# A change to a kernel

A Trainium2 kernel in raw Bass for eight cores. Each change is traced through the code before it is run; then its result is given, and at the end why.

## The inputs

From the reference program:

~~~python
D_MODEL = 2048
BATCH = 1
SEQ = 128
DEPTH = 1
DEC_BATCH = 1
DEC_SEQ = 512
PAST_LEN = 128
GRID_W = 64
D_A = 1024
H_B = 32
HEAD_DIM = 64
D_B = H_B * HEAD_DIM
LORA_W = 96
LORA_A = 96
LORA_G = 256
N_DIR = 2
PEER_HEADS = 8
N_KEYS = 128
N_EXPERTS = N_KEYS * N_KEYS
D_KEY = 256
HALF_KEY = D_KEY // 2
PEER_TOPK = 16
TOKEN_BLOCK = 128
RMS_EPS = 1e-6
GN_EPS = 64e-5
IN_WIDTHS = (D_A, D_A, D_A, D_B, D_B, D_B, LORA_W, LORA_W, LORA_A, LORA_A, LORA_G, D_MODEL, D_MODEL)
D_IN = 3 * D_A + 3 * D_B + 2 * LORA_W + 2 * LORA_A + LORA_G + 2 * D_MODEL
kernel_name = "hybrid_conv_rwkv7_peer_prefix_dit"
_drawn_inputs = setup_inputs
def setup_inputs(seed: int = 0) -> dict:
    key = jax.random.key(seed)
    ks = iter(jax.random.split(key, 32))
    nrm = lambda shape, s: jax.random.normal(next(ks), shape, jnp.float32) * s
    L = DEPTH
    return {
        "x_prompt": nrm((BATCH, SEQ, D_MODEL), 1.0),
        "x_sample": nrm((DEC_BATCH, DEC_SEQ, D_MODEL), 1.0),
        "state_rwkv": nrm((DEC_BATCH, L, N_DIR, H_B, HEAD_DIM, HEAD_DIM), 0.5),
        "c": nrm((DEC_BATCH, D_MODEL), 1.0),
        "c_ctx": nrm((D_MODEL,), 1.0),
        "w_ada": nrm((L, D_MODEL, 6 * D_MODEL), 0.5 * D_MODEL ** -0.5),
        "b_ada": nrm((L, 6 * D_MODEL), 0.01),
        "norm1_g": 1.0 + nrm((L, D_MODEL), 0.1),
        "norm2_g": 1.0 + nrm((L, D_MODEL), 0.1),
        "w_in": nrm((L, D_MODEL, D_IN), D_MODEL ** -0.5),
        "conv_w": nrm((L, 3, D_A), 0.5),
        "w_out_a": nrm((L, D_A, D_MODEL), D_A ** -0.5),
        "w0": nrm((L, N_DIR, D_B), 1.0),
        "w_up": nrm((L, N_DIR, LORA_W, D_B), 0.5 * LORA_W ** -0.5),
        "a0": nrm((L, N_DIR, D_B), 0.1),
        "a_up": nrm((L, N_DIR, LORA_A, D_B), 0.5 * LORA_A ** -0.5),
        "g_up": nrm((L, LORA_G, D_B), LORA_G ** -0.5),
        "k_k": 0.85 + nrm((L, D_B), 0.05),
        "k_a": 1.0 + nrm((L, D_B), 0.05),
        "r_k": nrm((L, H_B, HEAD_DIM), 0.1),
        "ln_g": 1.0 + nrm((L, D_B), 0.1),
        "ln_b": nrm((L, D_B), 0.01),
        "w_o": nrm((L, D_B, D_MODEL), D_B ** -0.5),
        "w_mix": nrm((L, D_MODEL, D_MODEL), D_MODEL ** -0.5),
        "w_q": nrm((L, D_MODEL, PEER_HEADS * D_KEY), D_MODEL ** -0.5),
        "sub_keys": nrm((L, 2, PEER_HEADS, N_KEYS, HALF_KEY), HALF_KEY ** -0.5),
        "u_tab": nrm((L, N_EXPERTS, D_MODEL), D_MODEL ** -0.5),
        "v_tab": nrm((L, N_EXPERTS, D_MODEL), 0.5),
        "final_g": 1.0 + nrm((D_MODEL,), 0.1),
    }
def setup_inputs(seed=0):
    import zlib
    import numpy as np
    out = dict(_drawn_inputs(seed))
    spreads = {}
    factors = {'state_rwkv': 8.0, 'b_ada': 2.871, 'k_k': 26.677, 'ln_g': 4.888, 'ln_b': 47.477}
    for name, (base, spread) in spreads.items():
        noise = np.random.default_rng([zlib.crc32(name.encode()), seed]).standard_normal(out[name].shape)
        drawn = base * np.exp(spread * noise) if base else spread * noise
        out[name] = __import__('jax').numpy.asarray(drawn.astype(out[name].dtype))
    for name, factor in factors.items():
        out[name] = (out[name] * factor).astype(out[name].dtype)
    return out
~~~

## The kernel

This version passes the check below. Parts that the changes do not touch are left out, as marked.

~~~python
from contextlib import ExitStack
import numpy as np
import concourse.bass as bass
from concourse import mybir
F32 = mybir.dt.float32
F32R = mybir.dt.float32r
U32 = mybir.dt.uint32
ALU = mybir.AluOpType
ACT = mybir.ActivationFunctionType
AX = mybir.AxisListType
P = 128
N_CORES = 8
# ... lines 13 to 20 left out
HEAD = 64
# ... lines 22 to 51 left out
UNITS = 2 * PAIRS
# ... lines 53 to 56 left out
class WeightStream:
# ... lines 58 to 66 left out
    def load(self, sync, r, slot):
        if r:
            sync.wait_ge(self.lo_done, 2 * r + slot - 1)
        sync.dma_start(self.raw[:, slot, :], self.dram[2 * r + slot]).then_inc(self.loaded[slot], 16)
    def split_hi(self, act, r, slot):
        act.wait_ge(self.loaded[slot], 16 * r + 16)
        if r:
            act.wait_ge(self.used, 2 * r + slot - 1)
        act.activation(self.hi[:, slot, :], self.raw[:, slot, :], ACT.Copy).then_inc(self.hi_done, 1)
    def split_lo(self, dve, r, slot):
        dve.wait_ge(self.hi_done, 2 * r + slot + 1)
        dve.tensor_tensor(self.lo[:, slot, :], self.raw[:, slot, :], self.hi[:, slot, :].bitcast(F32),
                          ALU.subtract).then_inc(self.lo_done, 1)
    def products(self, pe, r, slot, out, x_hi, x_lo, columns):
        pe.wait_ge(self.lo_done, 2 * r + slot + 1)
        for k in range(UK):
            w_hi = self.hi[:, slot, k * P:(k + 1) * P]
            w_lo = self.lo[:, slot, k * P:(k + 1) * P]
            for n, (w, x) in enumerate(((w_hi, x_hi), (w_hi, x_lo), (w_lo, x_hi))):
                for bank, t0, t1 in columns:
                    last = pe.matmul(out[:, bank, 0:t1 - t0], w, x[:, slot * UK + k, t0:t1],
                                     start=(slot == 0 and k == 0 and n == 0),
                                     stop=(slot == 1 and k == UK - 1 and n == 2))
# ... lines 90 to 96 left out
def modulation(nc, io, mod, cond_rows):
# ... lines 98 to 102 left out
    with ExitStack() as ctx:
        sb = lambda name, *shape: ctx.enter_context(nc.sbuf_tensor("m_" + name, [P, *shape], F32))
        sem = lambda name: nc.alloc_semaphore("m_" + name)
# ... lines 106 to 133 left out
        def _(act):
# ... lines 135 to 137 left out
            for i in range(N):
# ... lines 139 to 141 left out
                act.activation(sums[:, i % 2, :], ps[:, i % 2, :], ACT.Copy).then_inc(copied, 1)
# ... lines 143 to 187 left out
def norm(nc, io, name, x, gain, scale, shift, out_hi, out_lo, x_dram):
    with ExitStack() as ctx:
        sb = lambda n, *shape: ctx.enter_context(nc.sbuf_tensor(name + n, [P, *shape], F32))
        sem = lambda n: nc.alloc_semaphore(name + n)
# ... lines 192 to 207 left out
        def _(act):
# ... lines 209 to 217 left out
            for k in range(KT):
                act.wait_ge(shifted, 2 * (k + 1))
                act.activation(out_hi[:, k, :], out[:, k % 2, :], ACT.Copy).then_inc(hi_done, 1)
# ... lines 221 to 256 left out
def in_scan_order(kind):
    bank, first, end = kind[-1]
    n = NT if kind is ALL_COLUMNS else end - first
# ... lines 260 to 263 left out
def project(nc, io, name, dram, tiles, x_hi, x_lo, late=None):
    with ExitStack() as ctx:
        sem = lambda n: nc.alloc_semaphore(name + n)
# ... lines 267 to 282 left out
        def _(sync):
            if late:
                sync.dma_start(bias[:], io["b_ada"]).then_inc(bias_loaded, 16)
            for r in range(N):
                for slot in range(2):
                    ws.load(sync, r, slot)
# ... lines 289 to 294 left out
        def _(pe):
            for r in range(N):
                if r >= 2:
                    pe.wait_ge(copied, r - 1)
                for slot in range(2):
                    ws.products(pe, r, slot, ps[:, r % 2], x_hi, x_lo, tiles[r][1])
        @block.scalar
        def _(act):
            for slot in range(2):
                ws.split_hi(act, 0, slot)
            for r in range(N):
                if r + 1 < N:
                    for slot in range(2):
                        ws.split_hi(act, r + 1, slot)
# ... lines 309 to 326 left out
        def _(dve):
            for slot in range(2):
                ws.split_lo(dve, 0, slot)
            for r in range(N):
                for slot in range(2):
                    if r + 1 < N:
                        ws.split_lo(dve, r + 1, slot)
                    m = 2 * r + slot
# ... lines 335 to 342 left out
TOK = 64
NS, NCH = 7, 13
CH_OWN_A, CH_FA, CH_FB, CH_BA, CH_BB, CH_OWN_B = range(7, 13)
STEPS_IN_CHAIN = 7
K_B, K_K, K_V, K_A, K_W = range(5)
SLOT_F, SLOT_B, SLOT_OWN = range(3)
DIRS_OF = ((0, 1), (0, 1), (0, 1), (0, 1), (0,), (1,), (0, 1))
W_STACKS = ((0, 1, 2, 3), (4, 5, 6))
BATCHES = ((0, 1, 2, 3), (4, 5, 6))
LEVELS_DONE = 5
PT_INDEX = {**{c: c for c in range(STEPS_IN_CHAIN)}, CH_FB: 7, CH_BB: 8}
Q_INDEX = {**{c: c for c in range(STEPS_IN_CHAIN)}, CH_FA: 7, CH_FB: 8, CH_BA: 9, CH_BB: 10}
WITH_READ = ((CH_OWN_A, 0), (CH_FB, 1), (CH_BB, 2), (CH_OWN_B, 3))
OUT_SLOT = {CH_FA: SLOT_F, CH_FB: SLOT_F, CH_BA: SLOT_B, CH_BB: SLOT_B, CH_OWN_A: SLOT_OWN, CH_OWN_B: SLOT_OWN}
PREP_PE = ("w0", "w1", "a0", "a1", "sq0", "sq1", "cum00", "cum01", "cum10", "cum11")
PREP_ACT = ("square0", "square1", "sg0", "sg1", "aa0", "aa1", "log0", "log1", "root0", "root1",
# ... lines 359 to 364 stand in the diff
    return tuple(c for c in (2 * s, 2 * s + 1) if c < NCH)
def rwkv(nc, io, s_stored):
    W = UNITS * HEAD
    with ExitStack() as ctx:
        def sb(name, *shape, dt=F32):
            return ctx.enter_context(nc.sbuf_tensor("r_" + name, [P, *shape], dt))
        sem = lambda name: nc.alloc_semaphore("r_" + name)
        masks, causal = sb("masks", LEVELS_DONE + 1, TOK), sb("causal", 2, TOK)
# ... lines 373 to 380 left out
        sg = sb("sg", NS, W)
# ... lines 382 to 384 left out
        tok = sb("tok", NS, 5, W)
        ka, m = sb("ka", NS, UNITS, TOK), sb("m", NS, UNITS, TOK)
        brkr = sb("brkr", 3, 2, 2, PAIRS, TOK)
# ... lines 388 to 390 left out
        read_t, o_tok, bonus = sb("read_t", 4, PAIRS, TOK), sb("o_tok", 3, W), sb("bonus", 3, W)
# ... lines 392 to 396 left out
        bank = ctx.enter_context(nc.psum_tensor("r_bank", [P, 6, 512], F32))
        aux = ctx.enter_context(nc.psum_tensor("r_aux", [P, 2, 512], F32))
        CHAIN_BANK, O_BANKS, SEL_BANK = aux[:, 0], (aux[:, 1], aux[:, 0]), aux[:, 1]
# ... lines 400 to 407 left out
        ro_out, read_in, o_in = sem("ro_out"), sem("read_in"), sem("o_in")
# ... lines 409 to 414 left out
        after = lambda names, i, name: len(names) * i + names.index(name) + 1
# ... lines 416 to 420 left out
        half = lambda f: slice(f * TOK, (f + 1) * TOK)
        cols = lambda c: slice(c * TOK, (c + 1) * TOK)
        out_cols = lambda c: slice((c - CH_OWN_A) * TOK, (c - CH_OWN_A + 1) * TOK)
        unit = lambda p, h: slice(p * P + h * HEAD, p * P + (h + 1) * HEAD)
        q_of = lambda p, h: 2 * h + p
        both = lambda t: t.rearrange("p (a n) -> p a n", a=2)
        PH = ((0, 0), (0, 1), (1, 0), (1, 1))
        HALF_V = NV // 2
        aux_low = aux[:, :, 0:HALF_V]
        LOW_PARTS = ((0, HALF_V, (0, 1)), (HALF_V, 512, (0, 1)), (512, 640, (0,)), (640, 768, (1,)), (768, NV, (0, 1)))
        aux_place = lambda t0, t1: aux[:, t0 // HALF_V, t0 % HALF_V:t0 % HALF_V + t1 - t0]
        pq_first = lambda s: 4 if s % 2 == 0 else 2
        pq_bank = lambda s, f: bank[:, pq_first(s) + f]
        pq_pair = lambda s: bank[:, pq_first(s):pq_first(s) + 2]
        batch_stacks = lambda b: slice(BATCHES[b][0], BATCHES[b][-1] + 1)
        def pair_of(level, product, b):
            n = (4 * (level - 1) + 2 * product + b) % 3
            return bank[:, 2 * n:2 * n + 2].rearrange("p a n -> p (a n)")
        def in_pair(level, product, b):
            n = len(BATCHES[b]) * W
            return pair_of(level, product, b)[:, 0:n]
        def decay_low_pe(pe, i, n):
# ... lines 443 to 450 left out
            for s in W_STACKS[n]:
                rows = stack_rows(s)
                place = aux[0:rows, s % 4 // 2, (s % 2) * W:(s % 2 + 1) * W].rearrange("p (a n) -> p a n", a=PAIRS)
                for d in DIRS_OF[s]:
                    last = pe.matmul(place, low[:, 0, d, s * P:s * P + rows], up[:, :, d, :],
# ... lines 456 to 464 left out
        def squares_pe(pe, i, p):
            wait_act(pe, i, f"square{p}")
            wait_act(pe, i, "log0" if p else "aa1")
            for a in range(2):
                last = pe.matmul(aux[:, a, 0:HALF_V], head_ones[:], root(p)[:, a * HALF_V:(a + 1) * HALF_V],
                                 start=True, stop=True)
            last.then_inc(prep_pe, 1)
        def cumulate_pe(pe, i, p, n):
            wait_act(pe, i, "log1" if (p, n) == (0, 0) else f"em{p}0" if n else "em01")
            for s in W_STACKS[n]:
                for c in chunks_of(s):
                    f = c % 2
                    last = pe.matmul(aux[:, f, (s % 4) * P:(s % 4 + 1) * P], sg[half(f), s, p * P:(p + 1) * P], lm[half(f), :],
                                     start=True, stop=True)
            last.then_inc(prep_pe, 1)
        PREP_STEPS = (lambda pe, i: decay_low_pe(pe, i, 0), lambda pe, i: decay_low_pe(pe, i, 1),
# ... lines 481 to 484 left out
        def turn_pe(pe, i, s):
# ... lines 486 to 493 left out
            for k, src in enumerate((b_t, k_t, kv, a_t)):
                if s == NS - 1 and k < K_V:
                    continue
                for p in range(PAIRS):
                    of = src[:, p, 1, s * P:s * P + rows] if k == K_V else src[:, p, s * P:s * P + rows]
                    last = pe.transpose(bank[0:rows, k // 2, (k % 2) * W + p * P:(k % 2) * W + (p + 1) * P], of, ident[:])
            last.then_inc(t_out, 1)
        def products_pe(pe, i, s):
            if s:
                pe.wait_ge(set_in, NS * i + s)
                pe.wait_ge(m_in, NS * i + s)
            elif i:
# ... lines 506 to 512 stand in the diff
                        f = c % 2
                        pe.matmul(bank[half(f), 2 + h, p * TOK:(p + 1) * TOK], k_t[half(h), p, cols(c)], a_t[half(h), p, cols(c)],
                                  start=True, stop=True)
            for n, left in enumerate((b_t, k_t)):
                for p in range(PAIRS):
                    for h in range(2):
                        for c in chunks_of(s):
                            if c in OUT_SLOT:
# ... lines 521 to 523 left out
            for p in range(PAIRS):
                for h in range(2):
                    for c in chunks_of(s):
# ... lines 527 to 529 left out
        def first_w_pe(pe, i, n):
# ... lines 531 to 536 left out
            for s in (2 * n, 2 * n + 1):
                if s < NS:
                    for p, h in PH:
                        for c in chunks_of(s):
                            f, at = c % 2, (s % 2) * W + unit(p, h).start
                            last = pe.matmul(bank[half(f), 4 + n % 2, at:at + HEAD], ka[half(f), s, q_of(p, h), :],
                                             tok[half(f), s, K_V, unit(p, h)], start=True, stop=True)
            last.then_inc(w_out, 1)
        def bonus_pe(pe, i):
            pe.wait_ge(w_in, 4 * i + 3)
            for p in range(PAIRS):
                for rows, slot, t0, n in ((slice(0, P), SLOT_F, TOK, P), (slice(0, P), SLOT_B, 3 * TOK, P),
                                          (half(1), SLOT_OWN, 0, TOK), (half(0), SLOT_OWN, 5 * TOK, TOK)):
                    at = slot * UNITS + 2 * p
# ... lines 551 to 553 left out
        def inverse_pe(pe, i, prep):
            for level in range(1, LEVELS_DONE + 1):
                for b, stacks in enumerate(BATCHES):
                    done = 2 * (level - 1) + b
                    pe.wait_ge(x_ready, 10 * i + done + 1)
                    pe.wait_ge(ml_done, 10 * i + done + 1)
                    if level == 1:
                        pe.wait_ge(tok_in if b == 0 else set_in, NS * (i + 1))
                    for s in stacks:
                        for q in range(UNITS):
                            for f in range(len(chunks_of(s))):
                                at = ((s % 4) * UNITS + q) * TOK
# ... lines 566 to 572 stand in the diff
                        pe.wait_ge(bonus_in, i + 1)
                        pe.wait_ge(w_in, 4 * (i + 1))
                    pe.wait_ge(mx_in, 10 * i + done + 1)
                    for s in stacks:
                        for q in range(UNITS):
                            for f in range(len(chunks_of(s))):
                                at = ((s % 4) * UNITS + q) * TOK
# ... lines 580 to 586 stand in the diff
                pe.wait_ge(xt_ready, 12 * i + 11 + b)
            if s < 2:
                pe.wait_ge(w_in, 4 * (i + 1))
            else:
                pe.wait_ge(g_in, NS * i + s - 1)
            for p, h in PH:
                for c in chunks_of(s):
                    f = c % 2
                    place = bank[half(f), s % 2, :].rearrange("p (k n) -> p k n", k=2)[:, :, unit(p, h)]
                    last = pe.matmul(place, xt[half(f), s, q_of(p, h), :], tok[half(f), s, K_A:K_W + 1, unit(p, h)],
                                     start=True, stop=True)
            last.then_inc(g_out, 1)
        def carry_pe(pe, i, s):
# ... lines 600 to 610 left out
            tk = lambda f, k, p, h: tok[half(f), s, k, unit(p, h)]
            for p in range(PAIRS):
                for x_, h_ in ((0, 0), (1, 1), (0, 1), (1, 0)):
                    for c in chunks_of(s):
                        if c % 2 == x_ and c in PT_INDEX:
                            last = pe.matmul(pq_bank(s, x_)[half(h_), p * HEAD:(p + 1) * HEAD], tk(x_, K_A, p, h_), tk(x_, K_B, p, h_),
                                             start=True, stop=True)
                for left, right in ((K_B, K_W), (K_K, K_V)):
                    for x_, h_ in ((0, 0), (1, 1), (0, 1), (1, 0)):
                        for c in chunks_of(s):
                            if c % 2 == x_ and c in Q_INDEX:
                                last = pe.matmul(pq_bank(s, x_)[half(h_), P + p * HEAD:P + (p + 1) * HEAD],
                                                 tk(x_, left, p, h_), tk(x_, right, p, h_), start=(left == K_B), stop=(left == K_K))
            if s < NS - 1:
                last.then_inc(pq_out, 1)
            for c, n in WITH_READ:
                if c // 2 == s:
                    f = c % 2
                    for p, h in PH:
# ... lines 630 to 647 stand in the diff
                    for p, h in PH:
                        pe.matmul(CHAIN_BANK[half(h), (1 + d) * P + p * HEAD:(1 + d) * P + (p + 1) * HEAD],
                                  pt[half(h), PT_INDEX[at + 1], p, :], qs[half(h), Q_INDEX[at], p, :], start=True, stop=True)
            else:
                pe.wait_ge(step_in, STEPS_IN_CHAIN * i + c)
            for p, h in PH:
                last = pe.matmul(CHAIN_BANK[half(h), p * HEAD:(p + 1) * HEAD], pt[half(h), c, p, :], s_hat[half(h), c % 2, p, :],
                                 start=True, stop=True)
            last.then_inc(step_out, 1)
        def outputs_pe(pe, i):
# ... lines 658 to 660 left out
            state = {CH_OWN_A: lambda h, p: s_a[half(h), p, :], CH_OWN_B: lambda h, p: s_hat[half(h), STEPS_IN_CHAIN % 2, p, :],
                     CH_FB: lambda h, p: qs[half(h), Q_INDEX[CH_FA], p, :], CH_BB: lambda h, p: qs[half(h), Q_INDEX[CH_BA], p, :]}
            for p in range(PAIRS):
                for c, n in WITH_READ:
                    for h in range(2):
                        at = OUT_SLOT[c] * P + p * HEAD
# ... lines 667 to 669 left out
        def select_pe(pe, i):
            pe.wait_ge(o_added, i + 1)
            for p in range(PAIRS):
                for s, src in enumerate((o_tok, bonus)):
                    of = src[:, :, p * P:(p + 1) * P]
                    t0 = (2 * p + s) * P
                    pe.matmul(SEL_BANK[:, t0:t0 + OWN_S], of[:, SLOT_OWN], sel_own[:], start=True, stop=True)
                    pe.matmul(SEL_BANK[:, t0 + OWN_S:t0 + NO], of[:, SLOT_F], sel_p[:, 0:OWN_P], start=True, stop=False)
                    last = pe.matmul(SEL_BANK[:, t0 + OWN_S:t0 + NO], of[:, SLOT_B], sel_p[:, OWN_P:], start=False, stop=True)
            last.then_inc(sel_out, 1)
        def prepare_act(act, k, i):
            if k == 0:
# ... lines 682 to 687 left out
                act.activation(sg[:, 0:4].rearrange("p s n -> p (s n)"), aux[:].rearrange("p a n -> p (a n)"), ACT.Sigmoid
                               ).then_inc(prep_act, 1)
            if k == 1:
                wait_pe(act, i, "w1")
                act.activation(sg[:, 4:6].rearrange("p s n -> p (s n)"), aux[:, 0], ACT.Sigmoid)
                act.activation(sg[0:TOK, 6], aux[0:TOK, 1, 0:W], ACT.Sigmoid).then_inc(prep_act, 1)
# ... lines 694 to 705 left out
            if k >= 6:
# ... lines 707 to 711 left out
                if n == 0:
                    act.activation(by_half(flat[:, 0:8]), aux[:].rearrange("p a (s t) -> p a s t", t=P), ACT.Exp, scale=DECAY_RATE)
                    act.activation(e_l[:, p, 0:TOK], aux[:, 1, 3 * P:3 * P + TOK], ACT.Exp, scale=-DECAY_RATE).then_inc(prep_act, 1)
                else:
                    four = aux[:, :, 0:2 * P].rearrange("p a (s t) -> p a s t", t=P)
                    act.activation(by_half(flat[:, 8:12]), four, ACT.Exp, scale=DECAY_RATE)
                    act.activation(flat[:, 12], aux[:, 0, 2 * P:3 * P], ACT.Exp, scale=DECAY_RATE)
                    act.activation(e_l[:, p, TOK:5 * TOK].rearrange("p (s a t) -> p a s t", a=2, t=TOK), four[:, :, :, 0:TOK],
                                   ACT.Exp, scale=-DECAY_RATE)
                    act.activation(e_l[:, p, 5 * TOK:], aux[:, 0, 2 * P:2 * P + TOK], ACT.Exp, scale=-DECAY_RATE).then_inc(prep_act, 1)
# ... lines 722 to 726 left out
        def turn_act(act, i, s):
            act.wait_ge(t_out, NS * i + s + 1)
            if s < NS - 1:
                act.activation(tok[:, s, K_B:K_W].rearrange("p k n -> p (k n)"), bank[:, 0:2].rearrange("p a n -> p (a n)"), ACT.Copy
                               ).then_inc(tok_in, 1)
            else:
                act.activation(tok[0:TOK, s, K_V:K_W].rearrange("p k n -> p (k n)"), bank[0:TOK, 1], ACT.Copy).then_inc(tok_in, 1)
            act.wait_ge(b_out, NS * i + s + 1)
            rows = slice(0, stack_rows(s))
            act.activation(m[rows, s].rearrange("p (h a) t -> p h (a t)", a=2), bank[rows, 4:6, 0:P], ACT.Copy).then_inc(m_in, 1)
        def first_w_act(act, i, n):
            act.wait_ge(w_out, 4 * i + n + 1)
            if n < 3:
                act.activation(tok[:, 2 * n:2 * n + 2, K_W, :], bank[:, 4 + n % 2].rearrange("p (s n) -> p s n", s=2), ACT.Copy
                               ).then_inc(w_in, 1)
            else:
                act.activation(tok[0:TOK, 6, K_W, :], bank[0:TOK, 5, 0:W], ACT.Copy).then_inc(w_in, 1)
        def inverse_act(act, i, prep):
            for level in range(1, LEVELS_DONE + 1):
                for b in range(2):
                    done = 2 * (level - 1) + b
                    act.wait_ge(mx_out, 10 * i + done + 1)
                    if level > 1:
# ... lines 750 to 764 stand in the diff
            if i >= 2:
                act.wait_ge(own_stored[i % 2], 16 * (i // 2))
            act.activation(picked[:, i % 2], SEL_BANK.rearrange("p (a s t) -> p a s t", a=PAIRS, s=2)[:, :, :, 0:NO],
                           ACT.Copy).then_inc(sel_in, 1)
        def prepare_dve(dve, k, i):
            step = lambda instruction: instruction.then_inc(prep_dve, 1)
            if k == 5:
                for p in range(PAIRS):
                    wait_act(dve, i, f"root{p}")
                    if i:
                        dve.wait_ge(b_out, NS * i)
                    step(dve.scalar_tensor_tensor(a_t[:, p], kv[:, p, 0, :], param(PAIRS * i + p, 0), root(p), ALU.mult, ALU.mult))
            if k in (7, 9):
                p = (k - 7) // 2
                chunks = lambda t: t.rearrange("p (c t) -> p c t", t=TOK)
                wait_act(dve, i, f"em{p}1")
                wait_pool(dve, i, f"aa_kk{p}")
                step(dve.tensor_tensor(chunks(a_t[:, p]), chunks(a_t[:, p]), em[:, p, :, 1, :], ALU.mult))
                step(dve.scalar_tensor_tensor(chunks(b_t[:, p]), chunks(b_t[:, p]), -1.0, em[:, p, :, 0, :], ALU.mult, ALU.mult))
                step(dve.tensor_tensor(r_t[:, i % 2, p], r_in[:, p], e_l[:, p], ALU.mult))
        def finish_prepare_dve(dve, i):
            step = lambda instruction: instruction.then_inc(prep_dve, 1)
            chunks = lambda t: t.rearrange("p (c t) -> p c t", t=TOK)
            for p in range(PAIRS):
                wait_pool(dve, i, f"kd{p}")
                step(dve.tensor_tensor(chunks(k_t[:, p]), chunks(aa[:, p]), em[:, p, :, 0, :], ALU.mult))
                step(dve.scalar_tensor_tensor(rkd[:, p], r_in[:, p], param(PAIRS * i + p, 3), aa[:, p, CH_OWN_A * TOK:],
                                              ALU.mult, ALU.mult))
            step(dve.reciprocal(e_h[:, i % 2], em[:, :, :, 0, TOK - 1]))
        def products_dve(dve, i, s):
# ... lines 795 to 797 left out
            outs = [c for c in chunks_of(s) if c in OUT_SLOT]
# ... lines 799 to 806 left out
            dve.tensor_tensor(brkr[at, OUT_SLOT[outs[-1]]].rearrange("p h k a t -> p h (k a) t"),
                              bank[at, 2:4, P:3 * P].rearrange("p h (k t) -> p h k t", t=TOK),
                              causal[at, 1, None, None, :].to_broadcast((n, 2, 2 * PAIRS, TOK)), ALU.mult).then_inc(set_in, 1)
        def bonus_dve(dve, i):
            dve.wait_ge(bonus_out, i + 1)
            for n, (rows, slots, src) in enumerate(((slice(0, P), slice(0, 2), tok[:, 4:6, K_V, :]),
                                                    (half(1), slice(2, 3), tok[half(1), 3:4, K_V, :]),
                                                    (half(0), slice(2, 3), tok[half(0), 6:7, K_V, :]))):
# ... lines 815 to 819 left out
        def first_inverse_dve(dve, i, b):
            stacks, at = BATCHES[b], batch_stacks(b)
            shape = (P, len(stacks), UNITS, TOK)
            dve.wait_ge(m_in, NS * i + stacks[-1] + 1)
            dve.tensor_tensor(xt[:, at], m[:, at], masks[:, 0, None, None, :].to_broadcast(shape), ALU.mult).then_inc(xt_part, 1)
            dve.wait_ge(xt_part, 2 * i + b + 1)
            dve.tensor_tensor(xt[:, at], xt[:, at], eye64[:, None, None, :].to_broadcast(shape), ALU.add).then_inc(xt_ready, 1)
            dve.wait_ge(xt_ready, 12 * i + b + 1)
            flat = lambda t: t[:, at].rearrange("p s q t -> p (s q t)")
# ... lines 829 to 835 stand in the diff
                    dve.wait_ge(add_out, 10 * i + done + 1)
                    dve.tensor_tensor(flat(xt), flat(xt), in_pair(level, 1, b), ALU.add).then_inc(xt_ready, 1)
# ... lines 838 to 844 stand in the diff
            by = lambda t: t.rearrange("p f (a v) -> p f a v", a=PAIRS)
            n, f = len(pts), pts[0] % 2
            dve.tensor_tensor(pt[:, PT_INDEX[pts[0]]:PT_INDEX[pts[0]] + n], by(pq_pair(s)[:, f:f + n, 0:P]),
                              eye64[:, None, None, :].to_broadcast((P, n, PAIRS, HEAD)), ALU.add).then_inc(pt_in, 1)
            n = len(q_s)
            if s == 0:
                dve.wait_ge(coef, 9 * i + 8)
            scale = c_q[:, :, q_s[0]:q_s[0] + n].rearrange("p a c -> p c a")[:, :, :, None]
            dve.tensor_tensor(qs[:, Q_INDEX[q_s[0]]:Q_INDEX[q_s[0]] + n], by(pq_pair(s)[:, 0:n, P:2 * P]),
                              scale.to_broadcast((P, n, PAIRS, HEAD)), ALU.mult).then_inc(q_in, 1)
        def finish_carry_dve(dve, i):
            for p in range(PAIRS):
                if p == 0:
# ... lines 858 to 864 stand in the diff
            dve.tensor_tensor(read_t[:, 3], pq_bank(NS - 1, 0)[:, 0:P].rearrange("p (a t) -> p a t", a=PAIRS),
                              r_of[:, 2, :, 1, :], ALU.add).then_inc(read_in, 1)
        def chain_dve(dve, i, c):
            now, to = CHAIN_BANK[:, 0:P].rearrange("p (a v) -> p a v", a=PAIRS), (c + 1) % 2
            dve.wait_ge(step_out, STEPS_IN_CHAIN * i + c + 1)
            if c % 2:
                for p in range(PAIRS):
                    last = dve.scalar_tensor_tensor(s_hat[:, to, p, :], now[:, p], hop[:, p, c:c + 1], qs[:, c, p, :], ALU.mult, ALU.add)
# ... lines 873 to 890 left out
            for p in range(PAIRS):
                if n:
                    last = dve.scalar_tensor_tensor(s_a[:, p, :], z[:, p, :], c_a[:, p, n:n + 1], s_a[:, p, :], ALU.mult, ALU.add)
                else:
                    last = dve.tensor_scalar(s_a[:, p, :], z[:, p, :], c_a[:, p, 0:1], None, ALU.mult)
            last.then_inc(s_a_done, 1)
            if c == 0:
                dve.wait_ge(final_part, i + 1)
# ... lines 899 to 904 stand in the diff
                out = by_pair(o_tok[half(1)])[:, :, :, h, :]
                dve.tensor_tensor(out, out, place(h, half(1)), ALU.add)
                out = by_pair(o_tok[half(0)])[:, SLOT_OWN, :, h, :]
                last = dve.tensor_tensor(out, out, place(h, half(0))[:, SLOT_OWN], ALU.add)
            last.then_inc(o_added, 1)
        def inverse_pool(pool, i, prep):
            for level in range(1, LEVELS_DONE + 1):
                for b, stacks in enumerate(BATCHES):
                    if level == 1:
                        pool.wait_ge(m_in, NS * i + stacks[-1] + 1)
                    else:
                        pool.wait_ge(mx_out, 10 * i + 2 * (level - 2) + b + 1)
                    n = len(stacks)
                    pool.tensor_tensor(m_l[:, b, 0:n], m[:, batch_stacks(b)],
                                       masks[:, level, None, None, :].to_broadcast((P, n, UNITS, TOK)), ALU.mult).then_inc(ml_done, 1)
                if level == 2:
                    coefficients_pool(pool, i)
                if level in (4, 5):
                    prep(level - 4)
        def coefficients_pool(pool, i):
# ... lines 925 to 938 left out
            step(pool.tensor_tensor(hop[:, :, 6:7], h[:, :, 6:7], h[:, :, CH_OWN_B:CH_OWN_B + 1], ALU.mult))
            pool.tensor_tensor(c_a[:], c_a[:], h[:, :, CH_OWN_A:CH_OWN_A + 1].to_broadcast((P, PAIRS, 4)), ALU.mult)
            step(pool.tensor_tensor(c_b[:, :, 3:4], h[:, :, CH_OWN_B:CH_OWN_B + 1], over(ends[:, 3:4], 1), ALU.mult))
# ... lines 942 to 960 left out
        def _(pe):
            pe.wait_ge(const_loaded, 16 * CONSTS)
            pe.wait_ge(ready, READY)
            for step in PREP_STEPS:
                step(pe, 0)
            for s in range(NS):
                turn_pe(pe, 0, s)
                products_pe(pe, 0, s)
            for n in range(4):
                first_w_pe(pe, 0, n)
# ... lines 971 to 977 stand in the diff
                    carry_pe(pe, i, s - 1)
                carry_pe(pe, i, NS - 1)
                for s in range(NS):
                    chain_pe(pe, i, s)
                    if more:
                        turn_pe(pe, i + 1, s)
                        products_pe(pe, i + 1, s)
                outputs_pe(pe, i)
                if more:
# ... lines 987 to 989 left out
                if more:
                    bonus_pe(pe, i + 1)
        @block.scalar
        def _(act):
            act.wait_ge(const_loaded, 16 * CONSTS)
            act.wait_ge(ready, READY)
            for k in range(len(PREP_STEPS)):
                prepare_act(act, k, 0)
            for s in range(NS):
                turn_act(act, 0, s)
            for n in range(4):
# ... lines 1001 to 1007 stand in the diff
                        turn_act(act, i + 1, s)
                    for n in range(4):
                        first_w_act(act, i + 1, n)
                select_act(act, i)
        @block.vector
        def _(dve):
            dve.wait_ge(const_loaded, 16 * CONSTS)
            dirs, lora = b_t[:], em[:].rearrange("p a c m t -> p (a c m t)").rearrange("p (n t) -> p n t", n=4)
# ... lines 1016 to 1026 left out
            dve.tensor_scalar(lm[:, TOK:], causal[:, 0], -1.0, 0.5, ALU.mult, ALU.add).then_inc(ready, 1)
            dve.wait_ge(ready, READY)
            for k in range(len(PREP_STEPS)):
                prepare_dve(dve, k, 0)
            finish_prepare_dve(dve, 0)
            for s in range(NS):
                products_dve(dve, 0, s)
            for b in range(2):
                first_inverse_dve(dve, 0, b)
# ... lines 1036 to 1042 stand in the diff
                        dve.wait_ge(bonus_out, i + 1)
                        finish_prepare_dve(dve, i + 1)
                finish_carry_dve(dve, i)
                for s in range(NS):
# ... lines 1047 to 1057 stand in the diff
        def _(pool):
            pool.wait_ge(const_loaded, 16 * CONSTS)
            pool.wait_ge(ready, READY)
            for k in range(2):
                prepare_pool(pool, k, 0)
            for i in range(N_GROUPS):
                inverse_pool(pool, i, lambda k: prepare_pool(pool, k, i + 1) if i + 1 < N_GROUPS else None)
        @block.sync
# ... lines 1066 to 1120 left out
def finish_rwkv(nc, io, gd, y):
    PIECES = ((0, 6), (6, 12), (12, 16))
    with ExitStack() as ctx:
        sb = lambda s, *shape: ctx.enter_context(nc.sbuf_tensor("f_" + s, [P, *shape], F32))
        sem = lambda s: nc.alloc_semaphore("f_" + s)
# ... lines 1126 to 1212 left out
def norm_own(nc, io, name, x, n, groups, gain, scale, shift, out, x_dram=None, out_dram=None, stored=None, ws=None):
    QUARTERS, KQ = 4, KT // 4
    with ExitStack() as ctx:
        sb = lambda s, *shape: ctx.enter_context(nc.sbuf_tensor(name + s, [P, *shape], F32))
        sem = lambda s: nc.alloc_semaphore(name + s)
# ... lines 1218 to 1284 left out
def conv_own(nc, io, ws, h, z_out):
    with ExitStack() as ctx:
        sb = lambda s, *shape: ctx.enter_context(nc.sbuf_tensor("a_" + s, [P, *shape], F32))
        sem = lambda s: nc.alloc_semaphore("a_" + s)
# ... lines 1289 to 1325 left out
        def _(act):
            for j in range(ZT):
# ... lines 1328 to 1330 left out
                act.activation(c[:, j % 2, 0:width(j)], ps[:, j % 2, 0, 0:width(j)], ACT.Copy).then_inc(c_copied, 1)
# ... lines 1332 to 1352 left out
def gates_own(nc, io, ws, h, z, gated_a, gate_b, gd):
    UNITS = 5
    with ExitStack() as ctx:
        sem = lambda s: nc.alloc_semaphore("g_" + s)
# ... lines 1357 to 1398 left out
def merge_own(nc, io, ws, y, gated_a, gate_b, merged):
    with ExitStack() as ctx:
        sem = lambda s: nc.alloc_semaphore("mg_" + s)
# ... lines 1402 to 1424 left out
def mix_own(nc, io, ws, merged, gate1, x1):
    with ExitStack() as ctx:
        sem = lambda s: nc.alloc_semaphore("mx_" + s)
# ... lines 1428 to 1449 left out
def top_experts(nc, io, ws, h2, picks):
# ... lines 1451 to 1453 left out
    with ExitStack() as ctx:
        tok = lambda n, *shape, dt=F32: ctx.enter_context(nc.sbuf_tensor("t_" + n, [NO, *shape], dt))
        sem = lambda n: nc.alloc_semaphore("t_" + n)
# ... lines 1457 to 1459 left out
        iota, scores, rest = tok("iota", TOPK), tok("scores", 2, NB, N_KEYS), tok("rest", NB, N_KEYS)
        val, idx, idx_f = tok("val", 2, NB, TOPK), tok("idx", 2, NB, TOPK, dt=U32), tok("idx_f", 2, NB, TOPK)
        cand, cand_rest = tok("cand", NB, TOPK * TOPK), tok("cand_rest", NB, TOPK * TOPK)
        top, pos = tok("top", NB, TOPK), tok("pos", NB, TOPK, dt=U32)
        ab, ab_f = tok("ab", 2, NB, TOPK, dt=U32), tok("ab_f", 2, NB, TOPK)
        chosen = tok("chosen", 2, NB * TOPK, TOPK)
        carrier = tok("carrier", TOPK)
        res, total = tok("res", 3, NB, TOPK), tok("total", NB)
# ... lines 1468 to 1502 left out
        def _(act):
            for r in range(2 * H):
# ... lines 1505 to 1508 left out
                act.activation(q[:, half, :], q_ps[:, half, 0:NO], ACT.Copy).then_inc(q_copied, 1)
# ... lines 1510 to 1512 left out
                act.activation(scores[:, half, 0], s_ps[0:NO, half, 0:N_KEYS], ACT.Copy).then_inc(s_copied, 1)
# ... lines 1514 to 1594 left out
def experts_own(nc, io, h2, picks, x1, gate2):
    SLOTS = 4
    HALF_D = D // 2
    with ExitStack() as ctx:
        sb = lambda s, *shape, dt=F32: ctx.enter_context(nc.sbuf_tensor("e_" + s, [P, *shape], dt))
        sem = lambda s: nc.alloc_semaphore("e_" + s)
# ... lines 1601 to 1610 left out
        h_ps = ctx.enter_context(nc.psum_tensor("e_h_ps", [P, 2, HALF_D], F32))
# ... lines 1612 to 1639 left out
        def _(pe):
# ... lines 1641 to 1648 left out
            def spread_h(t):
                pe.wait_ge(one_ready, t + 1)
                for half in range(2):
# ... lines 1652 to 1655 left out
                    for c in range(2):
                        col = slice(half * HALF_D + c * 512, half * HALF_D + (c + 1) * 512)
                        place = h_ps[:, half, c * 512:(c + 1) * 512]
                        pe.matmul(place, pick_one[:, t % 2, :], h_hi[:, col], start=True, stop=False)
                        last = pe.matmul(place, pick_one[:, t % 2, :], h_lo[:, col], start=False, stop=True)
# ... lines 1661 to 1686 left out
        def _(act):
            act.wait_ge(turned, 1)
            act.activation(weights[:], o_ps[:, 1, 0:NO], ACT.Copy).then_inc(weights_ready, 1)
            act.wait_ge(h_turned, 1)
            for half in range(2):
                act.activation(h_hi[:, half * HALF_D:(half + 1) * HALF_D], h_ps[:, half, :], ACT.Copy).then_inc(hi_done, 1)
# ... lines 1693 to 1697 left out
            for c in range(4):
                act.activation(out_rows[:, c * 512:(c + 1) * 512], o_ps[0:NO, c, :], ACT.Copy).then_inc(out_copied, 1)
# ... lines 1700 to 1747 left out
def program(nc, io):
    y_stored, state_stored = nc.alloc_semaphore("y_stored"), nc.alloc_semaphore("state_stored")
    with ExitStack() as outer:
# ... lines 1751 to 1754 left out
        with ExitStack() as ctx:
# ... lines 1756 to 1759 left out
            with nc.sbuf_tensor("x_in", [P, KT, NT], F32) as x:
                phase(norm, nc, io, "n1_", x, io["norm1_g"], scale1, shift1, h_hi, h_lo, x_dram=io["x"])
            phase(project, nc, io, "lr", io["w_lora"],
                  [(io["lora"][n], ALL_COLUMNS, (ACT.Tanh, ACT.Copy)[n // 2]) for n in range(4)], h_hi, h_lo)
            phase(project, nc, io, "kvr", io["w_kvr"],
                  [(io["kv"][n], ALL_COLUMNS, ACT.Copy) for n in range(2 * NJ)]
                  + [(io["r"][n], OUT_COLUMNS, ACT.Copy) for n in range(NJ)], h_hi, h_lo, late=(mod, cond_rows))
# ... lines 1767 to 1771 left out
        with nc.sbuf_tensor("h_own", [P, KT, NE], F32) as h_own, nc.sbuf_tensor("z_own", [P, ZT, WIDE], F32) as z_own:
            with nc.sbuf_tensor("x_ext", [P, KT, NE], F32) as x_ext:
# ... lines 1774 to 1777 left out
        with nc.sbuf_tensor("y_own", [P, KT, WIDE], F32) as y_own, nc.sbuf_tensor("merged", [P, KT, WIDE], F32) as merged:
# ... lines 1779 to 1781 left out
        with (nc.sbuf_tensor("h2", [P, KT, WIDE], F32) as h2,
              nc.sbuf_tensor("picks", [NO, 3, PEER_HEADS, TOPK], F32) as picks):
# ... lines 1784 to 1786 left out
        with nc.sbuf_tensor("y_out", [P, KT, NO], F32) as y_out:
# ... lines 1788 to 1802 left out
    before, after = max(p - 1, 0), min(p + OWN_P, T_PROMPT - 1)
# ... lines 1804 to 1806 left out
    first, last = float(core > 0), float(core < N_CORES - 1)
# ... lines 1808 to 1826 left out
def layout(x_prompt, x_sample, state_rwkv, c, c_ctx, w_ada, b_ada, norm1_g, norm2_g, w_in, conv_w,
# ... lines 1828 to 1854 left out
    level = lambda l: (i[:, None] >> (l + 1) == i >> (l + 1)) & (i[:, None] >> l & 1 == 0) & (i >> l & 1 == 1)
    f["r_masks"] = np.stack([level(l) for l in range(LEVELS)], 1).astype(np.float32)
# ... lines 1857 to 1873 left out
def kernel(**inputs):
# ... lines 1875 to 1880 left out
    io = {n: nc.dram_tensor("in_" + n, a.shape, mybir.dt.from_np(a.dtype), kind="ExternalInput").ap()
          for n, a in {**shared, **own[0]}.items()}
    for n, shape in SCRATCH.items():
        io[n] = nc.dram_tensor("s_" + n, shape, F32, kind="Internal").ap()
    for n, shape in OUTPUTS.items():
        io[n] = nc.dram_tensor("out_" + n, shape, F32, kind="ExternalOutput").ap()
# ... lines 1887 to 1894 left out
~~~

## The check

Each version is built for the chip and then run in the instruction-level simulator with its race detector on. The run must end, and the outputs must be finite and agree with the reference within bounds. A version can fail by a data race, a semaphore race, a deadlock, NaN or inf, wrong values, a read of memory that it has not written, or a refusal by the build. The simulator fills memory that was never written with NaN and refuses most reads of bytes that still belong to an earlier tile.

## Change 1, to the kernel above

~~~diff
--- before.py
+++ after.py
@@ -359,6 +359,7 @@
             "em00", "em01", "em10", "em11", "rate0", "rate1")
 PREP_DVE = ("kk0", "kk1", "a_t0", "b_t0", "r_t0", "a_t1", "b_t1", "r_t1", "k_t0", "rkd0", "k_t1", "rkd1", "e_h")
 PREP_POOL = ("aa_kk0", "aa_kk1", "kd0", "kd1")
+PREP_AT = {0: 0, 2: 1, 4: 2, 6: 3, 8: 4, 9: 5, 11: 6, 12: 7, 13: 8, 15: 9}
 def stack_rows(s):
     return P if s < NS - 1 else TOK
 def chunks_of(s):
@@ -506,7 +507,7 @@
                 pe.wait_ge(q_in, 6 * i)
                 pe.wait_ge(pt_in, 6 * i)
                 pe.wait_ge(read_in, i)
-                pe.wait_ge(o_in, i)
+                pe.wait_ge(o_in, 2 * i)
             for p in range(PAIRS):
                 for h in range(2):
                     for c in chunks_of(s):
@@ -566,7 +567,7 @@
                                 last = pe.matmul(pair_of(level, 0, b)[half(f), at:at + TOK], m_l[half(f), b, s % 4, q, :],
                                                  x[half(f), s, q, :], start=True, stop=True)
                     last.then_inc(mx_out, 1)
-                prep(2 * (level - 1))
+                    prep(4 * (level - 1) + b)
                 for b, stacks in enumerate(BATCHES):
                     done = 2 * (level - 1) + b
                     if level == 1 and b == 0:
@@ -580,7 +581,7 @@
                                 last = pe.matmul(pair_of(level, 1, b)[half(f), at:at + TOK], t_sb[half(f), s, q, :], xt[half(f), s, q, :],
                                                  start=True, stop=True)
                     last.then_inc(add_out, 1)
-                prep(2 * (level - 1) + 1)
+                    prep(4 * (level - 1) + 2 + b)
         def solve_pe(pe, i, s):
             b = s // 4
             if s in (0, 4):
@@ -630,18 +631,20 @@
                         place = (aux[half(h), 1, n * P + p * TOK:n * P + (p + 1) * TOK] if f else
                                  pq_bank(s, 0)[half(h), p * TOK:(p + 1) * TOK])
                         last = pe.matmul(place, tk(f, K_A, p, h), brkr[half(f), OUT_SLOT[c], h, 0, p, :], start=True, stop=True)
-            for c in chunks_of(s) if s in (4, 5) else (CH_OWN_A, CH_OWN_B) if s == NS - 1 else ():
-                f, slot = c % 2, OUT_SLOT[c]
-                for p, h in PH:
-                    place = (aux[half(f), 0, slot * W:(slot + 1) * W] if slot != SLOT_OWN else pq_bank(s, 1)[half(f), 0:W])[:, unit(p, h)]
-                    pe.matmul(place, brkr[half(f), slot, h, 0, p, :], tok[half(f), c // 2, K_W, unit(p, h)], start=True, stop=False)
-                    last = pe.matmul(place, brkr[half(f), slot, h, 1, p, :], tok[half(f), c // 2, K_V, unit(p, h)], start=False, stop=True)
-            if s == NS - 1:
+            pair = chunks_of(s) if s in (4, 5) else (CH_OWN_B, CH_OWN_A) if s == NS - 1 else ()
+            for p, h in PH if pair else ():
+                for n, kind in ((0, K_W), (1, K_V)):
+                    for c in pair:
+                        f, slot = c % 2, OUT_SLOT[c]
+                        place = (aux[half(f), 0, slot * W:(slot + 1) * W] if slot != SLOT_OWN else pq_bank(s, 1)[half(f), 0:W])[:, unit(p, h)]
+                        last = pe.matmul(place, brkr[half(f), slot, h, n, p, :], tok[half(f), c // 2, kind, unit(p, h)],
+                                         start=(n == 0), stop=(n == 1))
+            if s >= 5:
                 last.then_inc(ro_out, 1)
         def chain_pe(pe, i, c):
             if c == 0:
                 pe.wait_ge(s_first, i + 1)
-                pe.wait_ge(o_in, i + 1)
+                pe.wait_ge(o_in, 2 * i + 1)
                 pe.wait_ge(pt_in, 6 * (i + 1))
                 pe.wait_ge(q_in, 6 * (i + 1))
                 for d, at in enumerate((CH_FA, CH_BA)):
@@ -750,15 +753,17 @@
                         act.wait_ge(add_out, 10 * i + done - 1)
                     act.activation(t_sb[:, batch_stacks(b)].rearrange("p s q t -> p (s q t)"), in_pair(level, 0, b), ACT.Copy
                                    ).then_inc(mx_in, 1)
-                prep(2 * (level - 1))
-                prep(2 * (level - 1) + 1)
+                    prep(4 * (level - 1) + b)
+                for b in range(2):
+                    prep(4 * (level - 1) + 2 + b)
         def solve_act(act, i):
             for s in range(NS):
                 rows = slice(0, stack_rows(s))
                 act.wait_ge(g_out, NS * i + s + 1)
                 act.activation(tok[rows, s, K_A:K_W + 1].rearrange("p k n -> p (k n)"), bank[rows, s % 2], ACT.Copy).then_inc(g_in, 1)
-            act.wait_ge(ro_out, i + 1)
-            act.activation(o_tok[:, SLOT_F:SLOT_OWN].rearrange("p o n -> p (o n)"), aux[:, 0], ACT.Copy)
+            act.wait_ge(ro_out, 2 * i + 1)
+            act.activation(o_tok[:, SLOT_F:SLOT_OWN].rearrange("p o n -> p (o n)"), aux[:, 0], ACT.Copy).then_inc(o_in, 1)
+            act.wait_ge(ro_out, 2 * i + 2)
             act.activation(o_tok[:, SLOT_OWN], pq_bank(NS - 1, 1)[:, 0:W], ACT.Copy).then_inc(o_in, 1)
         def select_act(act, i):
             act.wait_ge(sel_out, i + 1)
@@ -829,7 +834,8 @@
             dve.transpose(flat(x), flat(xt)).then_inc(x_ready, 1)
         def inverse_dve(dve, i, prep):
             for level in range(1, LEVELS_DONE + 1):
-                prep(2 * (level - 1))
+                for b in range(2):
+                    prep(4 * (level - 1) + b)
                 for b in range(2):
                     done, at = 2 * (level - 1) + b, batch_stacks(b)
                     flat = lambda t: t[:, at].rearrange("p s q t -> p (s q t)")
@@ -838,7 +844,7 @@
                     if level < LEVELS_DONE:
                         dve.wait_ge(xt_ready, 12 * i + 2 + done + 1)
                         dve.transpose(flat(x), flat(xt)).then_inc(x_ready, 1)
-                prep(2 * (level - 1) + 1)
+                    prep(4 * (level - 1) + 2 + b)
         def carry_dve(dve, i, s):
             dve.wait_ge(pq_out, 6 * i + s + 1)
             pts, q_s = [c for c in chunks_of(s) if c in PT_INDEX], [c for c in chunks_of(s) if c in Q_INDEX]
@@ -858,7 +864,7 @@
                     dve.wait_ge(st_loaded[i % 2], 16 * PAIRS * (i // 2 + 1))
                 last = dve.tensor_scalar(s_hat[:, 0, p, :], st[:, i % 2, p, 0, :], e_h[:, i % 2, p, 0:1], None, ALU.mult)
             last.then_inc(s_first, 1)
-            dve.wait_ge(ro_out, i + 1)
+            dve.wait_ge(ro_out, 2 * i + 2)
             r_of = r_t[:, i % 2].rearrange("p a (n m t) -> p n a m t", m=2, t=TOK)
             dve.tensor_tensor(read_t[:, 0:3], aux[:, 1, 0:3 * P].rearrange("p (n a t) -> p n a t", a=PAIRS, t=TOK),
                               r_of[:, :, :, 0, :], ALU.add)
@@ -899,6 +905,7 @@
                 dve.tensor_tensor(s_out[:], s_out[:], qs[:, Q_INDEX[CH_FB]:Q_INDEX[CH_BB] + 1:2], ALU.add).then_inc(s_final, 1)
         def outputs_dve(dve, i):
             dve.wait_ge(o_out, i + 1)
+            dve.wait_ge(o_in, 2 * (i + 1))
             by_pair = lambda t: t.rearrange("p o (a h v) -> p o a h v", a=PAIRS, h=2)
             place = lambda h, rows: O_BANKS[h][rows, 0:3 * P].rearrange("p (o a v) -> p o a v", o=3, a=PAIRS)
             for h in range(2):
@@ -971,7 +978,7 @@
             bonus_pe(pe, 0)
             for i in range(N_GROUPS):
                 more = i + 1 < N_GROUPS
-                inverse_pe(pe, i, lambda k: PREP_STEPS[k](pe, i + 1) if more else None)
+                inverse_pe(pe, i, lambda n: PREP_STEPS[PREP_AT[n]](pe, i + 1) if more and n in PREP_AT else None)
                 solve_pe(pe, i, 0)
                 for s in range(1, NS):
                     solve_pe(pe, i, s)
@@ -1001,7 +1008,7 @@
                 first_w_act(act, 0, n)
             for i in range(N_GROUPS):
                 more = i + 1 < N_GROUPS
-                inverse_act(act, i, lambda k: prepare_act(act, k, i + 1) if more else None)
+                inverse_act(act, i, lambda n: prepare_act(act, PREP_AT[n], i + 1) if more and n in PREP_AT else None)
                 solve_act(act, i)
                 if more:
                     for s in range(NS):
@@ -1036,7 +1043,7 @@
             bonus_dve(dve, 0)
             for i in range(N_GROUPS):
                 more = i + 1 < N_GROUPS
-                inverse_dve(dve, i, lambda k: prepare_dve(dve, k, i + 1) if more else None)
+                inverse_dve(dve, i, lambda n: prepare_dve(dve, PREP_AT[n], i + 1) if more and n in PREP_AT else None)
                 for s in range(NS - 1):
                     carry_dve(dve, i, s)
                     if s == 2 and more:
@@ -1047,11 +1054,9 @@
                     chain_dve(dve, i, s)
                     if more:
                         products_dve(dve, i + 1, s)
-                        if s == 4:
-                            first_inverse_dve(dve, i + 1, 0)
                 outputs_dve(dve, i)
-                if more:
-                    first_inverse_dve(dve, i + 1, 1)
+                for b in range(2) if more else ():
+                    first_inverse_dve(dve, i + 1, b)
                 if more:
                     bonus_dve(dve, i + 1)
         @block.gpsimd
~~~

### Trace

1. The hunks in order.
   - `PREP_AT` sends sub-slots n to prep steps k: 0→0, 2→1, 4→2, 6→3, 8→4, 9→5, 11→6, 12→7, 13→8, 15→9.
   - `products_pe`: the `o_in` wait becomes 2i.
   - `inverse_pe`: four prep calls per level, one after each batch's product (scratch `aux`).
   - `carry_pe`: matmul order into `aux[:, 0]` and `pq_bank(6, 1)`; `ro_out` now rises at s = 5 and s = 6.
   - `chain_pe`: `o_in` 2i+1.
   - `inverse_act`: the same four slots.
   - `solve_act`: two `ro_out` waits, two `o_in` increments.
   - `inverse_dve`: two slots before the adds, one after each add.
   - `finish_carry_dve`: `ro_out` 2i+2.
   - `outputs_dve`: new wait `o_in` 2(i+1).
   - Three call sites use `PREP_AT`.
   - `first_inverse_dve` for batch 0 moves behind `outputs_dve`, where that for batch 1 already stood.

2. Does every step still run once, in order? The values of `PREP_AT` are 0..9 ascending with ascending keys, and n runs 0..19. Each engine calls n in ascending order, so the order of increments on `prep_pe`, `prep_act` and `prep_dve` is that of k, as `after(names, i, name)` needs. `PREP_AT[n]` is evaluated only when `n in PREP_AT`, so n = 1 raises nothing.

3. Slots of `aux` at level 1. PE issues mx(1,0), then step 0 (`w0`), then mx(1,1). ACT copies batch 0 after mx(1,0), then step 0 waits for `w0`; its copy of batch 1 needs mx(1,1), which PE issues after `w0` without waiting for that ACT step. PE step 1 at n = 2 reuses `aux` after `sg0`, which ACT makes at n = 0. The waits of `decay_low_pe` (lines 443 to 450) are left out. The earlier step 0 also preceded every level-1 `mx_in` wait, so no printed wait that covered `SEL_BANK` has been lost.

4. At level 3, a middle trip, DVE now waits before its adds: could that be a cycle?
   - PE: mx(3,0), n = 8 `squares_pe(0)` waits `square0` and `aa1` (ACT n = 6, level 2).
   - ACT: copy (3,0), needing mx_out(3,0) and `add_out` 10i+3, then n = 8 makes `log0`.
   - PE: mx(3,1), n = 9 `squares_pe(1)` waits `log0`, then raises `sq1`.
   - ACT: copy (3,1), n = 9 gives `log1`, `root0`, `root1`, going by the name order.
   - DVE: n = 9, step 5, waits `root0` and `root1`, then does the level-3 adds.

   Both PE products need only x_ready of level 2, which DVE raised before. No link points back to the level-3 adds, so this closes.

5. Level 4. PE n = 11 (`cum00`) waits `log1`; ACT n = 11 makes `em00`. PE mx(4,0), n = 12 waits `em00`; ACT after copy (4,0) makes `em01`. PE mx(4,1), n = 13 waits `em01`; ACT after copy (4,1) makes `em10`. PE n = 15, after add(4,1), waits `em10`.

   DVE n = 12 (step 7) waits `em01` and `aa_kk0`; n = 15 (step 9) waits `em11` and `aa_kk1`.

6. Pool was not moved: it still prepares at levels 4 and 5. Can DVE at n = 15 wait for ever? The body of `prepare_pool` is left out. If `aa_kk1` belongs to Pool's level-4 call, it follows masks that wait only mx_out of level 3. If it belongs to level 5, Pool waits mx_out(4,0) and mx_out(4,1), which PE issued before n = 15. Neither waits on DVE's step 9, whose input `kk1` was made at n = 9. Both placements come through.

7. ACT makes `em00` for group i+1 at n = 11, a level sooner. Who may still read group i's `em`? `finish_prepare_dve` for group i lies before `products_pe(i)` needs are met. `coefficients_pool` at level 2 has unprinted operands; but Pool raises ml_done(3) after it, PE's mx(3,1) waits that, and ACT's copy (3,1) precedes n = 11. The GPSIMD page of the Trainium skill has each core take instructions in turn, so a completion across all cores at level 3 leaves no core in the earlier ones. For this write the order holds.

8. New matmul order. Chunks 8, 9 are stack 4, 10, 11 stack 5, 7 the upper half of stack 3, 12 the lower half of stack 6. For each (p, h): n = 0 with f = 0 starts in partitions 0–63, n = 0 with f = 1 starts in 64–127, then both n = 1 accumulate. Does the second start wipe the first group's written bits? The PSUM page of the Trainium skill confines the clear to bank × the quadrants written; f = 0 owns quadrants 0–1, f = 1 owns 2–3, so both partial sums survive. The next (p, h) starts only after the former group has had n = 1. At s = 6 the pair is (12, 7), f = 0 then 1, in bank 5: the same separation. The same page places the measured row-tile collision in one bank × quadrant; the row tiles here write different quadrants.

9. `ro_out` split. At s = 5 `last` is the final matmul of slot B; slot F was written at s = 4. The tensor engine page says matmuls complete in program order, so value 2i+1 covers all 512 columns of `aux[:, 0]`. While ACT reads that bank, PE's carry 6 writes bank 4 (`pq_bank(6, 0)`, chunk 12's read) and bank 5: chunk 12 is in neither `PT_INDEX` nor `Q_INDEX`. No collision. The second copy waits 2i+2 and reads bank 5, complete then. DVE's `read_t` waits 2i+2, covering `aux[:, 1]` and bank 4.

10. Looser `chain_pe` wait: 2i+1 frees `aux[:, 0]` just as the first copy ends, and the chain writes only that bank. Who now protects bank 5? `products_pe(i+1, 0)`, with its i one higher, waits `o_in` 2(i+1), before writing banks 2–5; `turn_pe` before it writes banks 0–1. Who protects `o_tok[:, SLOT_OWN]`, updated in place by DVE? Formerly the chain's wait did; the new `outputs_dve` wait for 2(i+1) does. Increments come from ACT alone, in order: 1, 2, 3, 4, so no wait can be met by another's increment.

11. `o_tok` rewritten in the next group: ACT passes `select_act`, which waits `sel_out` i+1, before `solve_act` of i+1, so the earlier first copy does not reach PE's select reads. `aux` at carry 3: `solve_pe(4)` before it waits `g_in`, raised by ACT after all preps, so step 9's read has ended.

12. `first_inverse_dve(i+1, 0)` moved later. Its `x_ready` is wanted only by `inverse_pe(i+1)`; `outputs_dve` needs `o_out`, and PE reaches `outputs_pe` without `x_ready`. `xt_part` and `xt_ready` counts keep batch order 0, 1. `m` is intact until the next group's `turn_act`. No cycle arises.

13. Weighing: no fault was found in the printed lines. The riskiest new overlap is PE's chain writing `aux[:, 0]` with bank 5 still being copied; `pe.wait_ge(o_in, 2 * i)` in `products_pe` protects bank 5 and the new `outputs_dve` wait protects `o_tok[:, SLOT_OWN]`. What remains are the omitted waits of the prep steps and any unprinted use of `o_in` or `ro_out`. The forecast is a pass.

Verdict before the run: it passes the check (chance of passing: 87 in 100).

### Result

The version passed the check. It also gave the right result on a Trainium2 chip.

## Why change 1 passed

A near version failed with a data race:

~~~text
RaceCondition: Single-core race (core 0)
READ(r_o_tok) without proper synchronization with prior op WRITE(r_o_tok) which is Activation instruction #853, but this READ is only synchronized with Activation instructions through #852.
Prior Instruction I-17831 : ACT Activation wait:S[r_ro_out]>=16 out=[dt.float32@r_o_tok_set+512:[[768, 128], [1, 256]]] in=[dt.float32@r_bank_set+2560:[[3072, 128], [1, 256]], 0, 1, 0] func=ActivationFunctionType.Copy  update:S[r_o_in]++1
[cut]
~~~

From that version to this one:

~~~diff
--- before.py
+++ after.py
@@ -906,4 +906,5 @@
         def outputs_dve(dve, i):
             dve.wait_ge(o_out, i + 1)
+            dve.wait_ge(o_in, 2 * (i + 1))
             by_pair = lambda t: t.rearrange("p o (a h v) -> p o a h v", a=PAIRS, h=2)
             place = lambda h, rows: O_BANKS[h][rows, 0:3 * P].rearrange("p (o a v) -> p o a v", o=3, a=PAIRS)
~~~

The easiest place to break is the own slot of `o_tok`. `chain_pe` now waits only `pe.wait_ge(o_in, 2 * i + 1)`, the copy of `aux[:, 0]`, so `o_out` alone no longer implies in every group that ACT has finished `o_tok[:, SLOT_OWN]`, which `outputs_dve` updates in place. The added `dve.wait_ge(o_in, 2 * (i + 1))` restores that.

The near version lacks just this line. Its message names the ACT write at `r_o_tok_set+512`, two slots of 256, from `r_bank_set+2560`, bank 5 of 512: the second copy in `solve_act`. The reader is covered only through #852, likely the first copy; the message does not name it, but the added line makes `outputs_dve` the likely reader.

The wait `S[r_ro_out]>=16` is 2i + 2 with i = 7, likely the last group (8 groups if 32 heads go in fours; `N_GROUPS` is not printed). When `more` holds, `products_pe(pe, i + 1, s)` at s = 0 waits `o_in` for both copies before `outputs_pe`, so `o_out` then covers both. A last group has no such call.

The rule, from code and message: a wait at 2i + 1 orders only the first of two copies.

The trace in hindsight. The forecast was right. Step 10 decided it: it asked who protects `o_tok[:, SLOT_OWN]` and named the new wait, though not that the last group alone depends on it.

Step 4, "need only x_ready of level 2", is false: each product also waits `pe.wait_ge(ml_done, 10 * i + done + 1)`; Pool raises level 3's after level 2's `mx_out` and after `coefficients_pool`, whose waits are left out; nothing printed points back to the level-3 adds, and the pass shows no cycle.

Step 5, "Level 4. PE n = 11", is false: 4·(3−1)+2+1 = 11 is level 3's last slot, after add(3,1).

Steps 3, 6 and 7 rested on left-out lines: the waits in `decay_low_pe`, the body of `prepare_pool`, and the operands of `coefficients_pool`. The pass and the correct chip result settle those doubts for this version.

To carry over. When one completion count is split in two and an early consumer's wait is lowered to the first, find every later reader that relied on the old wait, and check the last loop trip separately, where the next iteration's waits no longer stand in.
